# A change to a kernel

A Trainium2 kernel in Tile for eight cores. Each change is traced through the code before it is run; then its result is given, and at the end why.

## The inputs

From the reference program:

~~~python
D_MODEL = 1024
BATCH = 1
SEQ = 1024
DEPTH = 1
DEC_BATCH = 1
DEC_SEQ = 1024
PAST_LEN = 128
HEAD_DIM = 64
HEADS_PER_GROUP = 4
ATTN_PATTERNS = ((128, 1), (512, 4), (2048, 16))
N_ATTN_HEADS = HEADS_PER_GROUP * len(ATTN_PATTERNS)
ATTN_WIDTH = N_ATTN_HEADS * HEAD_DIM
ATTN_OUT_WIDTH = HEADS_PER_GROUP * HEAD_DIM
ROPE_DIM = HEAD_DIM // 4
ROPE_THETA = 500000.0
POOL_WINDOWS = (2, 4, 8, 16)
POOL_WIDTH = D_MODEL // 2
POOL_GROUP = POOL_WIDTH // len(POOL_WINDOWS)
IN_WIDTH = POOL_WIDTH + 3 * ATTN_WIDTH
D_FF = -(-8 * D_MODEL // (3 * 256)) * 256
BLOCK_Q = 64
NORM_EPS = 1e-6
kernel_name = "gated_pool_dilated_attn_encoder"
_drawn_inputs = setup_float32
def setup_float32(seed: int = 0) -> dict:
    key = jax.random.key(0)
    ks = jax.random.split(key, 18)
    f32 = jnp.float32
    def dense(k, shape, fan_in):
        return jax.random.normal(k, shape, f32) * (fan_in ** -0.5)
    def gain(k, shape):
        return 1.0 + 0.05 * jax.random.normal(k, shape, f32)
    return {
        "x_prompt": jax.random.normal(ks[0], (BATCH, SEQ, D_MODEL), f32),
        "x_sample": jax.random.normal(ks[1], (DEC_BATCH, DEC_SEQ, D_MODEL), f32),
        "norm_mix": gain(ks[2], (DEPTH, D_MODEL)),
        "w_in": dense(ks[3], (DEPTH, D_MODEL, IN_WIDTH), D_MODEL),
        "pool_maps": dense(ks[4], (DEPTH, len(POOL_WINDOWS), POOL_GROUP, POOL_GROUP), POOL_GROUP),
        "pool_scale": gain(ks[5], (DEPTH, POOL_WIDTH)),
        "w_up_pool": dense(ks[6], (DEPTH, POOL_WIDTH, D_MODEL), POOL_WIDTH),
        "w_up_attn": dense(ks[7], (DEPTH, ATTN_OUT_WIDTH, D_MODEL), ATTN_OUT_WIDTH),
        "w_gate": dense(ks[8], (DEPTH, D_MODEL, 2 * D_MODEL), D_MODEL),
        "b_gate": 0.02 * jax.random.normal(ks[9], (DEPTH, 2 * D_MODEL), f32),
        "w_out": dense(ks[10], (DEPTH, D_MODEL, D_MODEL), D_MODEL),
        "norm_ffn": gain(ks[11], (DEPTH, D_MODEL)),
        "w_ffn_gate": dense(ks[12], (DEPTH, D_MODEL, D_FF), D_MODEL),
        "w_ffn_up": dense(ks[13], (DEPTH, D_MODEL, D_FF), D_MODEL),
        "w_ffn_down": dense(ks[14], (DEPTH, D_FF, D_MODEL), D_FF),
        "norm_final": gain(ks[15], (D_MODEL,)),
    }
def setup_float32(seed=0):
    import zlib
    import numpy as np
    out = dict(_drawn_inputs(seed))
    spreads = {}
    factors = {'b_gate': 8.0}
    for name, (base, spread) in spreads.items():
        noise = np.random.default_rng([zlib.crc32(name.encode()), seed]).standard_normal(out[name].shape)
        drawn = base * np.exp(spread * noise) if base else spread * noise
        out[name] = __import__('jax').numpy.asarray(drawn.astype(out[name].dtype))
    for name, factor in factors.items():
        out[name] = (out[name] * factor).astype(out[name].dtype)
    return out
def setup_inputs():
    return {k: jnp.asarray(v).astype(jnp.bfloat16) for k, v in setup_float32(0).items()}
~~~

## The kernel

This version passes the check below.

~~~python
import numpy as np
import ml_dtypes
import concourse.bass as bass
from concourse import mybir
from concourse.kernels.custom_comms.mesh import (
    tile_mesh_allgather_device,
    tile_mesh_alltoall_device,
)
BF = mybir.dt.bfloat16
F32 = mybir.dt.float32
ACT = mybir.ActivationFunctionType
ALU = mybir.AluOpType
GROUPS = [list(range(8))]
EPS = 1e-6
NEG = -1e30
def input_shard_spec():
    return {}
def _tables():
    half = 8
    inv = (500000.0 ** (-np.arange(half, dtype=np.float32) / half)).astype(np.float32)
    ang = np.arange(1024, dtype=np.float32)[:, None] * inv[None, :]
    cos, sin = np.cos(ang).T, np.sin(ang).T
    c = np.ones((128, 1024), np.float32)
    s = np.zeros((128, 1024), np.float32)
    rot = np.zeros((128, 128), np.float32)
    for b in (0, 64):
        c[b : b + 8] = cos
        c[b + 8 : b + 16] = cos
        s[b : b + 8] = sin
        s[b + 8 : b + 16] = sin
        for e in range(8):
            rot[b + e + 8, b + e] = -1.0
            rot[b + e, b + e + 8] = 1.0
    q = np.arange(128)[:, None]
    k = np.arange(256)[None, :]
    mid = np.where((k >= q) & (k <= q + 128), 0.0, NEG)
    first = np.where(np.abs(k - q) <= 64, 0.0, NEG)
    last = np.where(np.abs(k - 128 - q) <= 64, 0.0, NEG)
    k2 = np.arange(128)[None, :]
    m2 = np.where((q % 2) == (k2 % 2), 0.0, NEG)
    ident = np.eye(128)
    pos = np.arange(1024)
    icnt = np.zeros((4, 1024), np.float32)
    for i, w in enumerate((2, 4, 8, 16)):
        lo = np.clip(pos - w // 2, 0, 1024)
        hi = np.clip(pos + w // 2, 0, 1024)
        icnt[i] = 1.0 / (hi - lo).astype(np.float32)
    bf = ml_dtypes.bfloat16
    return (
        ident.astype(bf),
        np.concatenate([rot, mid, first, last, m2], axis=1).astype(bf),
        np.concatenate([c, s], axis=1).astype(bf),
        icnt,
    )
def kernel(tc, ins, outs):
    nc = tc.nc
    pid = nc.partition_id()
    E = mybir.EngineType
    with tc.manual_schedule(engines={E.PE, E.SP, E.Activation, E.DVE}):
        _body(tc, nc, pid, ins, outs)
def _body(tc, nc, pid, ins, outs):
    hh = pid & 3
    seq = pid >> 2
    idn_np, pack_np, cs_np, icnt_np = _tables()
    idn_d = nc.inline_tensor(idn_np)
    pack_d = nc.inline_tensor(pack_np)
    cs_d = nc.inline_tensor(cs_np)
    icnt_d = nc.inline_tensor(icnt_np)
    w_in = ins["w_in"][0]
    xs_d = (ins["x_prompt"][0], ins["x_sample"][0])
    with (
        tc.sbuf_pool(name="const", bufs=1) as cp,
        tc.sbuf_pool(name="act", bufs=1) as ap,
        tc.sbuf_pool(name="work", bufs=2) as wp,
        tc.sbuf_pool(name="wring", bufs=1) as rp,
        tc.tile_pool(name="dram", bufs=1, space=bass.MemoryType.DRAM) as dp,
        tc.psum_pool(name="ps", bufs=1) as pp,
    ):
        def bank(tag, dt=F32, shape=(128, 512)):
            return pp.tile(list(shape), dt, name="ps" + tag, tag=tag, bufs=2)
        def wtile(nm):
            return rp.tile([128, 4096], BF, name=nm, tag="wring", bufs=7)
        e_ctx = tc.sbuf_pool(name="early", bufs=1)
        ep = e_ctx.__enter__()
        warm = cp.tile([128, 1], F32, name="warm")
        nc.vector.memset(warm[:], 0.0)
        nc.scalar.activation(warm[:], warm[:], ACT.Exp)
        x_seq = [ep.tile([128, 2, 1024], BF, name=f"x_seq{i}", tag=f"X{i}") for i in range(4)]
        is_a = seq < 1
        is_b = seq > 0
        def load_x(i):
            src = [x[256 * i : 256 * i + 256, :].rearrange("(t p) f -> p t f", p=128) for x in xs_d]
            nc.sync.dma_start(x_seq[i][:], src[0], cond=is_a, bounds_check="skip_entire_dma")
            nc.sync.dma_start(x_seq[i][:], src[1], cond=is_b, bounds_check="skip_entire_dma")
        wqkv = ep.tile([128, 8, 9, 64], BF, name="wqkv", tag="W")
        wq_src = w_in[:, 512:2816].rearrange(
            "(kt p) (t g hd e) -> p kt t g (hd e)", p=128, t=3, g=3, hd=4
        )
        col = hh * 64
        def wq_load(sl, t, g):
            nc.sync.dma_start(wqkv[:, :, sl, :], wq_src[:, :, t, g, bass.ds(col, 64)])
        load_x(0)
        idn = cp.tile([128, 128], BF, name="idn")
        nc.sync.dma_start(idn[:], idn_d[:, :])
        ident = idn[:, 0:128]
        vrow = cp.tile([32, 128], BF, name="vrow")
        nc.sync.dma_start(vrow[0:8, :], ins["norm_mix"][0].rearrange("(m p) -> m p", p=128))
        nc.sync.dma_start(vrow[8:16, :], ins["norm_ffn"][0].rearrange("(m p) -> m p", p=128))
        nc.sync.dma_start(vrow[16:32, :], ins["b_gate"][0].rearrange("(m p) -> m p", p=128))
        load_x(1)
        for g in range(3):
            wq_load(6 + g, 2, g)
        load_x(2)
        load_x(3)
        wq_load(2, 0, 2)
        wq_load(3, 1, 2)
        pack = cp.tile([128, 1024 + 0], BF, name="pack")
        nc.sync.dma_start(pack[:], pack_d[:, :])
        rotm = pack[:, 0:128]
        m_mid, m_first, m_last = (pack[:, 128 + 256 * i : 384 + 256 * i] for i in range(3))
        m2 = pack[:, 896:1024]
        cs = ep.tile([128, 2048], BF, name="cs")
        nc.sync.dma_start(cs[:], cs_d[:, :])
        wq_load(0, 0, 0)
        wq_load(1, 0, 1)
        wq_load(4, 1, 0)
        wq_load(5, 1, 1)
        wpool = ep.tile([128, 8, 128], BF, name="wpool")
        nc.sync.dma_start(
            wpool[:],
            w_in.rearrange("(kt p) c -> p kt c", p=128)[:, :, bass.ds(hh * 128, 128)],
        )
        xo = ap.tile([128, 2, 1024], BF, name="xo")
        for a in range(2):
            nc.sync.dma_start(xo[:, a, :], xs_d[a][bass.ds(pid * 128, 128), :])
        icnt = ep.tile([128, 1024], F32, name="icnt")
        nc.sync.dma_start(icnt[:], icnt_d[bass.ds(hh, 1), :].partition_broadcast(128))
        wg_src = ins["w_gate"][0].rearrange("(kt p) c -> p kt c", p=128)
        wg = []
        def load_wg(i):
            t = wtile("wg")
            nc.sync.dma_start(
                t[:].rearrange("p (kt c) -> p kt c", kt=8), wg_src[:, :, 512 * i : 512 * i + 512]
            )
            wg.append(t)
        load_wg(0)
        pmap = ep.tile([128, 128], BF, name="pmap")
        nc.sync.dma_start(
            pmap[:],
            ins["pool_maps"][0].rearrange("g c d -> (g c) d")[bass.ds(hh * 128, 128), :],
        )
        pscale = cp.tile([128, 1], BF, name="pscale")
        nc.sync.dma_start(
            pscale[:], ins["pool_scale"].rearrange("o (c u) -> (o c) u", u=1)[bass.ds(hh * 128, 128), :]
        )
        load_wg(1)
        load_wg(2)
        load_wg(3)
        wup = wtile("wup")
        nc.sync.dma_start(
            wup[:].rearrange("p (kt c) -> p kt c", kt=4),
            ins["w_up_pool"][0].rearrange("(kt p) c -> p kt c", p=128),
        )
        wua = ap.tile([128, 2, 1024], BF, name="wua")
        nc.sync.dma_start(wua[:], ins["w_up_attn"][0].rearrange("(kt p) c -> p kt c", p=128))
        wo_src = ins["w_out"][0].rearrange("(kt p) c -> p kt c", p=128)
        wo = []
        for i in range(2):
            t = wtile("wo")
            nc.sync.dma_start(
                t[:].rearrange("p (kt c) -> p kt c", kt=8), wo_src[:, :, 512 * i : 512 * i + 512]
            )
            wo.append(t)
        gfin = cp.tile([128, 1024], BF, name="gfin")
        nc.sync.dma_start(gfin[:], ins["norm_final"][:].unsqueeze(0).partition_broadcast(128))
        neghalf = cp.tile([128, 1], F32, name="neghalf")
        nc.gpsimd.memset(neghalf[:], -0.5)
        def rstd(ss_ap):
            v = wp.tile([128, 1], F32, name="rv", tag="rv", bufs=4)
            r = wp.tile([128, 1], F32, name="rr", tag="rr", bufs=4)
            nc.gpsimd.tensor_scalar(v[:], ss_ap, 1.0 / 1024, EPS, op0=ALU.mult, op1=ALU.add)
            nc.gpsimd.tensor_tensor(r[:], v[:], neghalf[:], op=ALU.pow)
            return r
        def sumsq(x_ap, dst):
            junk = wp.tile([128, 1024], BF, name="junk", tag="junk", bufs=2)
            nc.scalar.activation(junk[:, 0 : x_ap.shape[1]], x_ap, ACT.Square, accum_out=dst)
        def diag_of(r):
            d = wp.tile([128, 128], BF, name="diag", tag="diag", bufs=3)
            nc.vector.tensor_scalar(d[:], ident, r[:], None, op0=ALU.mult)
            return d
        def scaled_T(x_ap, d, gT, dst):
            for q in range(2):
                ps = bank("A", F32, (128, 4, 128))
                for kt in range(4):
                    c0 = 128 * (4 * q + kt)
                    nc.tensor.matmul(ps[:, kt, :], lhsT=x_ap[:, c0 : c0 + 128], rhs=d[:], start=True, stop=True)
                nc.vector.tensor_tensor(
                    dst[:, 4 * q : 4 * q + 4, :], ps[:],
                    gT[:, 4 * q : 4 * q + 4].unsqueeze(2).to_broadcast([128, 4, 128]), op=ALU.mult,
                )
        hT = ep.tile([128, 8, 1024], BF, name="hT")
        hO = ap.tile([128, 8, 256], BF, name="hO")
        vtok = ep.tile([128, 8, 3, 64], BF, name="vtok")
        vd = dp.tile([1024, 3, 64], BF, name="vd")
        ss_all = cp.tile([128, 12], F32, name="ss_all")
        gv = cp.tile([128, 32], F32, name="gv")
        gmT, gfT = gv[:, 0:8], gv[:, 8:16]
        bgh = gv[:, 16:32]
        q01 = ep.tile([128, 1024], BF, name="q01")
        k01 = ep.tile([128, 1024], BF, name="k01")
        q2 = ep.tile([64, 1024], BF, name="q2")
        k2 = ep.tile([64, 1024], BF, name="k2")
        def norm_start(i):
            src = x_seq[i // 2][:, i % 2, :] if i < 8 else xo[:, i - 8, :]
            sumsq(src, ss_all[:, i : i + 1])
            return src, diag_of(rstd(ss_all[:, i : i + 1]))
        def vproj(i):
            pv = bank("B")
            for kt in range(8):
                nc.tensor.matmul(
                    pv[:, 0:192], lhsT=hT[:, kt, i * 128 : i * 128 + 128], rhs=wqkv[:, kt, 6:9, :],
                    start=kt == 0, stop=kt == 7,
                )
            nc.scalar.copy(vtok[:, i], pv[:, 0:192].rearrange("p (g e) -> p g e", g=3))
        rope_pending = []
        def qk_mm(hf, c):
            s0 = (0, 4, 2)[c]
            sl = slice(512 * hf, 512 * hf + 512)
            ps = bank("M")
            for kt in range(8):
                nc.tensor.matmul(
                    ps[:], lhsT=wqkv[:, kt, s0 : s0 + 2, :].rearrange("p a e -> p (a e)"), rhs=hT[:, kt, sl],
                    start=kt == 0, stop=kt == 7,
                )
            qb = ep.tile([128, 512], BF, name="qb", tag="qb", bufs=2)
            nc.scalar.copy(qb[:], ps[:])
            rope_pending.append((hf, c, qb))
        def rope():
            hf, c, qb = rope_pending.pop(0)
            sl = slice(512 * hf, 512 * hf + 512)
            pr = bank("C")
            nc.tensor.matmul(pr[:], lhsT=rotm, rhs=qb[:], start=True, stop=True)
            t1 = ep.tile([128, 512], BF, name="t1", tag="t1", bufs=2)
            t2 = ep.tile([128, 512], BF, name="t2", tag="t2", bufs=2)
            nc.gpsimd.tensor_tensor(t1[:], qb[:], cs[:, sl], op=ALU.mult)
            nc.vector.tensor_tensor(t2[:], pr[:], cs[:, 1024 + 512 * hf : 1536 + 512 * hf], op=ALU.mult)
            if c == 2:
                nc.vector.tensor_tensor(q2[:, sl], t1[0:64], t2[0:64], op=ALU.add)
                nc.vector.tensor_tensor(k2[:, sl], t1[64:128], t2[64:128], op=ALU.add)
            else:
                nc.vector.tensor_tensor((q01, k01)[c][:, sl], t1[:], t2[:], op=ALU.add)
        vflat = vd[:].rearrange("n g e -> n (g e)")
        def vstore(hf):
            nc.gpsimd.dma_start(
                vflat[512 * hf : 512 * hf + 512, :].rearrange("(t p) c -> p t c", p=128),
                vtok[:, 4 * hf : 4 * hf + 4].rearrange("p t g e -> p t (g e)"),
            )
        st = norm_start(0)
        gps = bank("B", BF, (128, 1024))
        nc.tensor.transpose(gps[:, 0:32], vrow[:], ident[0:32, 0:32])
        nc.vector.tensor_copy(gv[:, 0:16], gps[:, 0:16])
        nc.vector.tensor_scalar(bgh, gps[:, 16:32], 0.5, None, op0=ALU.mult)
        after = {
            5: [lambda: qk_mm(0, 2)],
            6: [rope, lambda: qk_mm(0, 0)],
            7: [rope, lambda: qk_mm(0, 1)],
        }
        for i in range(8):
            src, d = st
            if i < 7:
                st = norm_start(i + 1)
            scaled_T(src, d, gmT, hT[:, :, i * 128 : i * 128 + 128])
            if i > 0:
                vproj(i - 1)
            if i == 4:
                vstore(0)
            for fn in after.get(i, ()):
                fn()
        st = norm_start(8)
        rope()
        vproj(7)
        vstore(1)
        v0 = ep.tile([128, 7, 64], BF, name="v0")
        nc.gpsimd.tensor_copy(v0[0:64], vtok[64:128, 0:7, 0, :])
        nc.gpsimd.tensor_copy(v0[64:128], vtok[0:64, 1:8, 0, :])
        v1 = ep.tile([128, 4, 2, 64], BF, name="v1")
        for b in range(2):
            nc.gpsimd.dma_start(
                v1[:, :, b, :], vd[512 * b : 512 * b + 512, 1, :].rearrange("(p r) e -> p r e", r=4)
            )
        v2 = ep.tile([128, 8, 64], BF, name="v2")
        nc.gpsimd.dma_start(v2[:], vd[:, 2, :].rearrange("(i c) e -> i c e", c=8))
        qk_mm(1, 2)
        src, d = st
        scaled_T(src, d, gmT, hO[:, :, 0:128])
        st = norm_start(9)
        rope()
        qk_mm(1, 0)
        src, d = st
        scaled_T(src, d, gmT, hO[:, :, 128:256])
        rope()
        qk_mm(1, 1)
        u = ep.tile([128, 1024], F32, name="u", tag="X1")
        ones = ep.tile([128, 512], BF, name="ones")
        nc.gpsimd.memset(ones[:], 1.0)
        cum = ep.tile([128, 1048], F32, name="cum", tag="X0")
        nc.gpsimd.memset(cum[:, 0:9], 0.0)
        pscale_f = cp.tile([128, 1], F32, name="pscale_f")
        nc.gpsimd.tensor_copy(pscale_f[:], pscale[:])
        def pool_mm(hf):
            ps = bank("M")
            for kt in range(8):
                nc.tensor.matmul(
                    ps[:], lhsT=wpool[:, kt, :], rhs=hT[:, kt, 512 * hf : 512 * hf + 512],
                    start=kt == 0, stop=kt == 7,
                )
            nc.scalar.copy(u[:, 512 * hf : 512 * hf + 512], ps[:])
        def pool_scan(hf):
            nc.vector.tensor_tensor_scan(
                cum[:, 9 + 512 * hf : 521 + 512 * hf], ones[:], u[:, 512 * hf : 512 * hf + 512],
                initial=0.0 if hf == 0 else cum[:, 520:521], op0=ALU.mult, op1=ALU.add,
            )
        pool_mm(0)
        rope()
        pool_mm(1)
        pool_scan(0)
        pool_scan(1)
        nc.gpsimd.tensor_copy(cum[:, 1033:1041], cum[:, 1032:1033].to_broadcast([128, 8]))
        w2 = nc.s_assert_within(
            ((hh & 1) + 1) * (((hh >> 1) * 3) + 1), 1, 8,
            skip_runtime_bounds_check_because="a power of two picked by two bits of the core index",
        )
        w2c = nc.s_assert_within(8 - w2, 0, 7, skip_runtime_bounds_check_because="w2 is 1 to 8")
        df = ep.tile([128, 1024], F32, name="df", tag="X2")
        pooled = ep.tile([128, 1024], BF, name="pooled")
        nc.gpsimd.tensor_tensor(
            df[:], cum[:, bass.ds(w2 + 8, 1024)], cum[:, bass.ds(w2c, 1024)], op=ALU.subtract
        )
        nc.gpsimd.tensor_tensor(df[:], df[:], icnt[:], op=ALU.mult)
        nc.gpsimd.tensor_tensor(pooled[:], df[:], u[:], op=ALU.subtract)
        mixp = ep.tile([128, 8, 128], BF, name="mixp")
        def pool_map(hf):
            ps = bank("M")
            nc.tensor.matmul(ps[:], lhsT=pmap[:], rhs=pooled[:, 512 * hf : 512 * hf + 512], start=True, stop=True)
            nc.scalar.activation(
                mixp[:, 4 * hf : 4 * hf + 4, :].rearrange("p t c -> p (t c)"), ps[:], ACT.Copy, scale=pscale_f[:]
            )
        th = ap.tile([128, 16, 256], BF, name="th")
        ga = ap.tile([128, 8, 256], BF, name="ga")
        pmx = ap.tile([128, 8, 128], BF, name="pmx")
        def gate(m):
            wv = wg[m // 4][:].rearrange("p (kt c) -> p kt c", kt=8)
            ps = bank("M")
            for kt in range(8):
                nc.tensor.matmul(
                    ps[:, 0:256], lhsT=wv[:, kt, 128 * (m % 4) : 128 * (m % 4) + 128], rhs=hO[:, kt, :],
                    start=kt == 0, stop=kt == 7,
                )
            nc.scalar.activation(th[:, m, :], ps[:, 0:256], ACT.Tanh, bias=bgh[:, m : m + 1], scale=0.5)
        def a_up(m):
            wupv = wup[:].rearrange("p (kt c) -> p kt c", kt=4)
            pmv = pmx[:].rearrange("p (a g) t -> p g a t", a=2)
            ps = bank("M")
            for kt in range(4):
                nc.tensor.matmul(
                    ps[:, 0:256], lhsT=wupv[:, kt, 128 * m : 128 * m + 128], rhs=pmv[:, kt],
                    start=kt == 0, stop=kt == 3,
                )
            nc.vector.scalar_tensor_tensor(
                ga[:, m, :], th[:, m, :], 1.0, ps[:, 0:256], op0=ALU.add, op1=ALU.mult
            )
        og = [ep.tile([128, 8, 66], F32, name=f"og{g}") for g in range(3)]
        jobs = []
        q2v = q2[:].rearrange("e (i c) -> e c i", c=8)
        k2v = k2[:].rearrange("e (i c) -> e c i", c=8)
        for c in range(8):
            jobs.append((2, c, q2v[:, c], k2v[:, c], m2, [v2[:, c, :]]))
        q1v = q01[64:128, :].rearrange("e (j r) -> e r j", r=4)
        k1v = k01[64:128, :].rearrange("e (j r) -> e r j", r=4)
        for r in range(4):
            for b in range(2):
                jobs.append(
                    (1, r * 2 + b, q1v[:, r, 128 * b : 128 * b + 128], k1v[:, r, :], (m_first, m_last)[b],
                     [v1[:, r, 0, :], v1[:, r, 1, :]])
                )
        for i in range(8):
            q_ap = q01[0:64, 128 * i : 128 * i + 128]
            if i == 0:
                jobs.append((0, i, q_ap, k01[0:64, 0:256], m_first, [vtok[:, 0, 0, :], vtok[:, 1, 0, :]]))
            elif i == 7:
                jobs.append((0, i, q_ap, k01[0:64, 768:1024], m_last, [vtok[:, 6, 0, :], vtok[:, 7, 0, :]]))
            else:
                jobs.append(
                    (0, i, q_ap, k01[0:64, 128 * i - 64 : 128 * i + 192], m_mid, [v0[:, i - 1, :], v0[:, i, :]])
                )
        pes, pTs = {}, {}
        po_now = [None]
        def at_S(j):
            g, t, q_ap, k_ap, mask, _ = jobs[j]
            n = mask.shape[1]
            ps = bank("B")
            nc.tensor.matmul(ps[:, 0:n], lhsT=q_ap, rhs=k_ap, start=True, stop=True)
            sm = ep.tile([128, 256], F32, name="sm", tag="sm", bufs=3)
            nm = og[g][:, t, 65:66]
            nc.vector.tensor_tensor_reduce(
                sm[:, 0:n], ps[:, 0:n], mask, scale=-0.125, scalar=1e38, op0=ALU.add, op1=ALU.min, accum_out=nm
            )
            pe = ep.tile([128, 256], BF, name="pe", tag="pe", bufs=3)
            nc.scalar.activation(
                pe[:, 0:n], sm[:, 0:n], ACT.Exp, bias=nm, scale=-1.0, accum_out=og[g][:, t, 64:65]
            )
            pes[j] = pe
        def at_T(j):
            n = len(jobs[j][5])
            pe = pes.pop(j)
            tp = bank("A", BF, (128, 8, 128))
            for i in range(n):
                nc.tensor.transpose(tp[:, i, :], pe[:, 128 * i : 128 * i + 128], ident)
            pT = ep.tile([128, 2, 128], BF, name="pT", tag="pT", bufs=3)
            nc.vector.tensor_copy(pT[:, 0:n, :], tp[:, 0:n, :])
            pTs[j] = pT
        def at_AV(j):
            g, t, _, _, _, vs = jobs[j]
            pT = pTs.pop(j)
            if j % 4 == 0:
                po_now[0] = bank("C", F32, (128, 4, 64))
            po = po_now[0]
            for i, v in enumerate(vs):
                nc.tensor.matmul(po[:, j % 4, :], lhsT=pT[:, i, :], rhs=v, start=i == 0, stop=i == len(vs) - 1)
            if j % 4 == 3:
                nc.scalar.copy(og[g][:, t - 3 : t + 1, 0:64], po[:])
        scr = [None, dp.tile([1024, 66], F32, name="scr1"), dp.tile([1024, 66], F32, name="scr2")]
        tg = [og[0], ep.tile([128, 8, 66], F32, name="t1g"), ep.tile([128, 8, 66], F32, name="t2g")]
        def to_tokens(g):
            if g == 2:
                nc.gpsimd.dma_start(scr[2][:].rearrange("(i c) e -> i c e", c=8), og[2][:])
            else:
                s1v = scr[1][:].rearrange("(b p r) e -> p r b e", b=2, r=4)
                o1v = og[1][:].rearrange("p (r b) e -> p r b e", b=2)
                for b in range(2):
                    nc.gpsimd.dma_start(s1v[:, :, b, :], o1v[:, :, b, :])
            nc.gpsimd.dma_start(tg[g][:], scr[g][:].rearrange("(t p) e -> p t e", p=128))
        m12 = ep.tile([128, 8, 66], F32, name="m12")
        def combine(eng, xs, out_nm, out_den, out_o, n, last):
            nc.vector.tensor_tensor(out_nm, xs[0][2], xs[1][2], op=ALU.min)
            w = wp.tile([128, 2, 8], F32, name="cw", tag="cw", bufs=2)
            for i in range(2):
                eng.tensor_tensor(w[:, i, 0:n], out_nm, xs[i][2], op=ALU.subtract)
            nc.scalar.activation(w[:, :, 0:n], w[:, :, 0:n], ACT.Exp)
            dd = wp.tile([128, 2, 8], F32, name="cd", tag="cd", bufs=2)
            for i in range(2):
                eng.tensor_tensor(dd[:, i, 0:n], w[:, i, 0:n], xs[i][1], op=ALU.mult)
            eng.tensor_tensor(out_den, dd[:, 0, 0:n], dd[:, 1, 0:n], op=ALU.add)
            if last:
                nc.vector.reciprocal(out_den, out_den)
                for i in range(2):
                    eng.tensor_tensor(w[:, i, 0:n], w[:, i, 0:n], out_den, op=ALU.mult)
            big = ep.tile([128, 2, 8, 64], F32, name="big", tag="big", bufs=2)
            for i in range(2):
                eng.tensor_tensor(
                    big[:, i, 0:n], xs[i][0], w[:, i, 0:n].unsqueeze(2).to_broadcast([128, n, 64]), op=ALU.mult
                )
            eng.tensor_tensor(out_o, big[:, 0, 0:n], big[:, 1, 0:n], op=ALU.add)
        def parts_of(t, lo, hi):
            return (t[:, lo:hi, 0:64], t[:, lo:hi, 64], t[:, lo:hi, 65])
        mrg = ep.tile([128, 8, 64], BF, name="mrg")
        fin = ep.tile([128, 2, 8], F32, name="fin")
        def pre_merge():
            combine(
                nc.gpsimd, [parts_of(tg[1], 0, 8), parts_of(tg[2], 0, 8)],
                m12[:, :, 65], m12[:, :, 64], m12[:, :, 0:64], 8, False,
            )
        def merge(hf):
            lo, hi = 4 * hf, 4 * hf + 4
            combine(
                nc.vector, [parts_of(tg[0], lo, hi), parts_of(m12, lo, hi)],
                fin[:, 0, lo:hi], fin[:, 1, lo:hi], mrg[:, lo:hi, :], 4, True,
            )
        gates = list(range(16))
        NJ = len(jobs)
        fill = {}
        for j in range(NJ + 3):
            if j < NJ:
                at_S(j)
            if 0 <= j - 2 < NJ:
                at_T(j - 2)
            if 0 <= j - 3 < NJ:
                at_AV(j - 3)
            if j == 10:
                to_tokens(2)
            if j == 18:
                to_tokens(1)
            if j == 3:
                pool_map(0)
            elif j == 4:
                pool_map(1)
                tile_mesh_alltoall_device(tc, pmx[:], mixp[:], replica_groups=GROUPS)
            elif j % 3 != 2 and len(gates) > 2:
                gate(gates.pop(0))
            if j == NJ:
                pre_merge()
        merge(0)
        merge(1)
        mrv = ap.tile([128, 8, 64], BF, name="mrv")
        tile_mesh_alltoall_device(tc, mrv[:], mrg[:], replica_groups=GROUPS)
        e_ctx.__exit__(None, None, None)
        l_ctx = tc.sbuf_pool(name="late", bufs=1, reuse_waits="tile")
        lp = l_ctx.__enter__()
        fg_src = ins["w_ffn_gate"][0].rearrange("(kt p) c -> p kt c", p=128)
        fu_src = ins["w_ffn_up"][0].rearrange("(kt p) c -> p kt c", p=128)
        fgu = []
        for j in range(11):
            t = wtile("fgu")
            tv = t[:].rearrange("p (u kt c) -> p u kt c", u=2, kt=8)
            nc.sync.dma_start(tv[:, 0], fg_src[:, :, 256 * j : 256 * j + 256])
            nc.sync.dma_start(tv[:, 1], fu_src[:, :, 256 * j : 256 * j + 256])
            fgu.append(tv)
        fd_src = ins["w_ffn_down"][0].rearrange("(ft p) c -> p ft c", p=128)
        fd = []
        for j in range(6):
            n = 4 if j < 5 else 2
            t = lp.tile([128, n, 1024], BF, name=f"fd{j}")
            nc.sync.dma_start(t[:], fd_src[:, 4 * j : 4 * j + n, :])
            fd.append(t)
        for m in gates:
            gate(m)
        for m in range(8):
            a_up(m)
        mT = ap.tile([128, 2, 256], BF, name="mT")
        tp = bank("A", BF, (128, 8, 128))
        for a in range(2):
            for kt in range(2):
                nc.tensor.transpose(
                    tp[:, kt * 2 + a, :],
                    mrv[:, 4 * a + 2 * kt : 4 * a + 2 * kt + 2, :].rearrange("p s e -> p (s e)"),
                    ident,
                )
        nc.vector.tensor_copy(mT[:].rearrange("p k t -> p (k t)"), tp[:, 0:4, :].rearrange("p a t -> p (a t)"))
        mixT = lp.tile([128, 8, 256], BF, name="mixT")
        for m in range(8):
            ps = bank("MC"[m % 2])
            for kt in range(2):
                nc.tensor.matmul(
                    ps[:, 0:256], lhsT=wua[:, kt, 128 * m : 128 * m + 128], rhs=mT[:, kt, :],
                    start=kt == 0, stop=kt == 1,
                )
            gb = wp.tile([128, 256], BF, name="gb", tag="gb", bufs=3)
            nc.vector.scalar_tensor_tensor(
                gb[:], th[:, 8 + m, :], 1.0, ps[:, 0:256], op0=ALU.add, op1=ALU.mult
            )
            nc.vector.tensor_tensor(mixT[:, m, :], gb[:], ga[:, m, :], op=ALU.add)
        x2 = lp.tile([128, 2, 1024], F32, name="x2")
        x2b = lp.tile([128, 2, 1024], BF, name="x2b")
        h2T = lp.tile([128, 8, 256], BF, name="h2T")
        sf = cp.tile([128, 2, 3], F32, name="sf")
        dg = []
        for a in range(2):
            for hf in range(2):
                ps = bank("MC"[hf])
                wv = wo[hf][:].rearrange("p (kt c) -> p kt c", kt=8)
                for kt in range(8):
                    nc.tensor.matmul(
                        ps[:], lhsT=mixT[:, kt, 128 * a : 128 * a + 128], rhs=wv[:, kt, :],
                        start=kt == 0, stop=kt == 7,
                    )
                sl = slice(512 * hf, 512 * hf + 512)
                nc.vector.scalar_tensor_tensor(
                    x2[:, a, sl], ps[:], 0.5, xo[:, a, sl], op0=ALU.mult, op1=ALU.add
                )
                nc.gpsimd.tensor_copy(x2b[:, a, sl], x2[:, a, sl])
                sumsq(x2[:, a, sl], sf[:, a, hf : hf + 1])
            nc.vector.tensor_tensor(sf[:, a, 2:3], sf[:, a, 0:1], sf[:, a, 1:2], op=ALU.add)
            dg.append(diag_of(rstd(sf[:, a, 2:3])))
        actT = lp.tile([128, 22, 256], BF, name="actT")
        def ffn_block(f, t0, t1):
            n = t1 - t0
            tv = fgu[f // 2]
            cl = slice(128 * (f % 2), 128 * (f % 2) + 128)
            pg = bank("MC"[f % 2])
            for w in range(2):
                for kt in range(8):
                    nc.tensor.matmul(
                        pg[:, 256 * w : 256 * w + n], lhsT=tv[:, w, kt, cl], rhs=h2T[:, kt, t0:t1],
                        start=kt == 0, stop=kt == 7,
                    )
            sg = wp.tile([128, 256], BF, name="sg", tag="sg", bufs=3)
            nc.scalar.activation(sg[:, 0:n], pg[:, 0:n], ACT.Silu)
            nc.vector.tensor_tensor(actT[:, f, t0:t1], pg[:, 256 : 256 + n], sg[:, 0:n], op=ALU.mult)
        scaled_T(x2b[:, 0, :], dg[0], gfT, h2T[:, :, 0:128])
        for f in range(3):
            ffn_block(f, 0, 128)
        scaled_T(x2b[:, 1, :], dg[1], gfT, h2T[:, :, 128:256])
        for f in range(3):
            ffn_block(f, 128, 256)
        for f in range(3, 22):
            ffn_block(f, 0, 256)
        for a in range(2):
            x3 = lp.tile([128, 1024], F32, name="x3", tag="x3", bufs=1)
            xg = lp.tile([128, 1024], F32, name="xg", tag="xg", bufs=1)
            y = wp.tile([128, 1024], BF, name="y", tag="y", bufs=2)
            s3 = wp.tile([128, 3], F32, name="s3", tag="s3", bufs=2)
            for hf in range(2):
                ps = bank("MC"[hf])
                for f in range(22):
                    nc.tensor.matmul(
                        ps[:], lhsT=actT[:, f, 128 * a : 128 * a + 128],
                        rhs=fd[f // 4][:, f % 4, 512 * hf : 512 * hf + 512],
                        start=f == 0, stop=f == 21,
                    )
                sl = slice(512 * hf, 512 * hf + 512)
                nc.vector.tensor_tensor(x3[:, sl], ps[:], x2[:, a, sl], op=ALU.add)
                sumsq(x3[:, sl], s3[:, hf : hf + 1])
                nc.gpsimd.tensor_tensor(xg[:, sl], x3[:, sl], gfin[:, sl], op=ALU.mult)
            nc.vector.tensor_tensor(s3[:, 2:3], s3[:, 0:1], s3[:, 1:2], op=ALU.add)
            r = rstd(s3[:, 2:3])
            nc.scalar.activation(y[:, 0:512], xg[:, 0:512], ACT.Copy, scale=r[:])
            nc.vector.tensor_scalar(y[:, 512:1024], xg[:, 512:1024], r[:], None, op0=ALU.mult)
            for hf in range(2):
                sl = slice(512 * hf, 512 * hf + 512)
                every = wtile("every")
                ev = every[:].rearrange("p (r f) -> p r f", r=8)
                tile_mesh_allgather_device(tc, ev, y[:, sl], "R p f -> S p R f", replica_groups=GROUPS)
                nc.sync.dma_start(
                    outs[a][0].rearrange("(r p) f -> p r f", p=128)[:, :, sl], ev,
                    cond=pid < 1, bounds_check="skip_entire_dma",
                )
        l_ctx.__exit__(None, None, None)
~~~

## The check

Each version is built for the chip and then run in the instruction-level simulator with its race detector on. The run must end, and the outputs must be finite and agree with the reference within bounds. A version can fail by a data race, a semaphore race, a deadlock, NaN or inf, wrong values, a read of memory that it has not written, or a refusal by the build. The simulator fills memory that was never written with NaN and refuses most reads of bytes that still belong to an earlier tile. Tile gives a tile its slot at its first write; tiles of one tag take their slots in the order in which the code first writes them, while other ready work may be reordered; a deadlock over slots is found when the kernel is built.

## Change 1, to the kernel above

~~~diff
--- before.py
+++ after.py
@@ -84,66 +84,54 @@
         ep = e_ctx.__enter__()
         warm = cp.tile([128, 1], F32, name="warm")
         nc.vector.memset(warm[:], 0.0)
-        nc.scalar.activation(warm[:], warm[:], ACT.Exp)
         x_seq = [ep.tile([128, 2, 1024], BF, name=f"x_seq{i}", tag=f"X{i}") for i in range(4)]
-        is_a = seq < 1
-        is_b = seq > 0
-        def load_x(i):
-            src = [x[256 * i : 256 * i + 256, :].rearrange("(t p) f -> p t f", p=128) for x in xs_d]
-            nc.sync.dma_start(x_seq[i][:], src[0], cond=is_a, bounds_check="skip_entire_dma")
-            nc.sync.dma_start(x_seq[i][:], src[1], cond=is_b, bounds_check="skip_entire_dma")
+        def load_x(x):
+            for i in range(4):
+                nc.sync.dma_start(x_seq[i][:], x[256 * i : 256 * i + 256, :].rearrange("(t p) f -> p t f", p=128))
+        with tc.If(seq < 1) as arm:
+            load_x(xs_d[0])
+        with arm.Else():
+            load_x(xs_d[1])
         wqkv = ep.tile([128, 8, 9, 64], BF, name="wqkv", tag="W")
         wq_src = w_in[:, 512:2816].rearrange(
             "(kt p) (t g hd e) -> p kt t g (hd e)", p=128, t=3, g=3, hd=4
         )
         col = hh * 64
-        def wq_load(sl, t, g):
-            nc.sync.dma_start(wqkv[:, :, sl, :], wq_src[:, :, t, g, bass.ds(col, 64)])
-        load_x(0)
+        def wq_load(eng, sl, t, g):
+            eng.dma_start(wqkv[:, :, sl, :], wq_src[:, :, t, g, bass.ds(col, 64)])
         idn = cp.tile([128, 128], BF, name="idn")
-        nc.sync.dma_start(idn[:], idn_d[:, :])
+        nc.scalar.dma_start(idn[:], idn_d[:, :])
         ident = idn[:, 0:128]
         vrow = cp.tile([32, 128], BF, name="vrow")
-        nc.sync.dma_start(vrow[0:8, :], ins["norm_mix"][0].rearrange("(m p) -> m p", p=128))
-        nc.sync.dma_start(vrow[8:16, :], ins["norm_ffn"][0].rearrange("(m p) -> m p", p=128))
-        nc.sync.dma_start(vrow[16:32, :], ins["b_gate"][0].rearrange("(m p) -> m p", p=128))
-        load_x(1)
+        nc.scalar.dma_start(vrow[0:8, :], ins["norm_mix"][0].rearrange("(m p) -> m p", p=128))
         for g in range(3):
-            wq_load(6 + g, 2, g)
-        load_x(2)
-        load_x(3)
-        wq_load(2, 0, 2)
-        wq_load(3, 1, 2)
-        pack = cp.tile([128, 1024 + 0], BF, name="pack")
+            wq_load(nc.scalar, 6 + g, 2, g)
+        nc.scalar.dma_start(vrow[8:16, :], ins["norm_ffn"][0].rearrange("(m p) -> m p", p=128))
+        nc.scalar.dma_start(vrow[16:32, :], ins["b_gate"][0].rearrange("(m p) -> m p", p=128))
+        nc.scalar.activation(warm[:], warm[:], ACT.Exp)
+        wq_load(nc.sync, 2, 0, 2)
+        wq_load(nc.sync, 3, 1, 2)
+        pack = cp.tile([128, 1024], BF, name="pack")
         nc.sync.dma_start(pack[:], pack_d[:, :])
         rotm = pack[:, 0:128]
         m_mid, m_first, m_last = (pack[:, 128 + 256 * i : 384 + 256 * i] for i in range(3))
         m2 = pack[:, 896:1024]
         cs = ep.tile([128, 2048], BF, name="cs")
         nc.sync.dma_start(cs[:], cs_d[:, :])
-        wq_load(0, 0, 0)
-        wq_load(1, 0, 1)
-        wq_load(4, 1, 0)
-        wq_load(5, 1, 1)
+        wq_load(nc.sync, 0, 0, 0)
+        wq_load(nc.sync, 1, 0, 1)
+        wq_load(nc.sync, 4, 1, 0)
+        wq_load(nc.sync, 5, 1, 1)
+        xo = ap.tile([128, 2, 1024], BF, name="xo")
+        for a in range(2):
+            nc.sync.dma_start(xo[:, a, :], xs_d[a][bass.ds(pid * 128, 128), :])
         wpool = ep.tile([128, 8, 128], BF, name="wpool")
         nc.sync.dma_start(
             wpool[:],
             w_in.rearrange("(kt p) c -> p kt c", p=128)[:, :, bass.ds(hh * 128, 128)],
         )
-        xo = ap.tile([128, 2, 1024], BF, name="xo")
-        for a in range(2):
-            nc.sync.dma_start(xo[:, a, :], xs_d[a][bass.ds(pid * 128, 128), :])
         icnt = ep.tile([128, 1024], F32, name="icnt")
         nc.sync.dma_start(icnt[:], icnt_d[bass.ds(hh, 1), :].partition_broadcast(128))
-        wg_src = ins["w_gate"][0].rearrange("(kt p) c -> p kt c", p=128)
-        wg = []
-        def load_wg(i):
-            t = wtile("wg")
-            nc.sync.dma_start(
-                t[:].rearrange("p (kt c) -> p kt c", kt=8), wg_src[:, :, 512 * i : 512 * i + 512]
-            )
-            wg.append(t)
-        load_wg(0)
         pmap = ep.tile([128, 128], BF, name="pmap")
         nc.sync.dma_start(
             pmap[:],
@@ -153,26 +141,25 @@
         nc.sync.dma_start(
             pscale[:], ins["pool_scale"].rearrange("o (c u) -> (o c) u", u=1)[bass.ds(hh * 128, 128), :]
         )
-        load_wg(1)
-        load_wg(2)
-        load_wg(3)
-        wup = wtile("wup")
-        nc.sync.dma_start(
-            wup[:].rearrange("p (kt c) -> p kt c", kt=4),
-            ins["w_up_pool"][0].rearrange("(kt p) c -> p kt c", p=128),
-        )
-        wua = ap.tile([128, 2, 1024], BF, name="wua")
-        nc.sync.dma_start(wua[:], ins["w_up_attn"][0].rearrange("(kt p) c -> p kt c", p=128))
+        wg_src = ins["w_gate"][0].rearrange("(kt p) c -> p kt c", p=128)
+        wg, wo = [], []
+        def load_wg(i):
+            t = wtile("wg")
+            nc.sync.dma_start(
+                t[:].rearrange("p (kt c) -> p kt c", kt=8), wg_src[:, :, 512 * i : 512 * i + 512]
+            )
+            wg.append(t)
         wo_src = ins["w_out"][0].rearrange("(kt p) c -> p kt c", p=128)
-        wo = []
-        for i in range(2):
+        def load_wo(i):
             t = wtile("wo")
             nc.sync.dma_start(
                 t[:].rearrange("p (kt c) -> p kt c", kt=8), wo_src[:, :, 512 * i : 512 * i + 512]
             )
             wo.append(t)
+        wua = ap.tile([128, 2, 1024], BF, name="wua")
         gfin = cp.tile([128, 1024], BF, name="gfin")
-        nc.sync.dma_start(gfin[:], ins["norm_final"][:].unsqueeze(0).partition_broadcast(128))
+        load_wg(0)
+        load_wg(1)
         neghalf = cp.tile([128, 1], F32, name="neghalf")
         nc.gpsimd.memset(neghalf[:], -0.5)
         def rstd(ss_ap):
@@ -242,7 +229,7 @@
             nc.tensor.matmul(pr[:], lhsT=rotm, rhs=qb[:], start=True, stop=True)
             t1 = ep.tile([128, 512], BF, name="t1", tag="t1", bufs=2)
             t2 = ep.tile([128, 512], BF, name="t2", tag="t2", bufs=2)
-            nc.gpsimd.tensor_tensor(t1[:], qb[:], cs[:, sl], op=ALU.mult)
+            nc.vector.tensor_tensor(t1[:], qb[:], cs[:, sl], op=ALU.mult)
             nc.vector.tensor_tensor(t2[:], pr[:], cs[:, 1024 + 512 * hf : 1536 + 512 * hf], op=ALU.mult)
             if c == 2:
                 nc.vector.tensor_tensor(q2[:, sl], t1[0:64], t2[0:64], op=ALU.add)
@@ -251,11 +238,13 @@
                 nc.vector.tensor_tensor((q01, k01)[c][:, sl], t1[:], t2[:], op=ALU.add)
         vflat = vd[:].rearrange("n g e -> n (g e)")
         def vstore(hf):
-            nc.gpsimd.dma_start(
+            nc.sync.dma_start(
                 vflat[512 * hf : 512 * hf + 512, :].rearrange("(t p) c -> p t c", p=128),
                 vtok[:, 4 * hf : 4 * hf + 4].rearrange("p t g e -> p t (g e)"),
             )
-        st = norm_start(0)
+        ones = ep.tile([128, 512], BF, name="ones")
+        nc.gpsimd.memset(ones[:], 1.0)
+        st = [norm_start(0), norm_start(1)]
         gps = bank("B", BF, (128, 1024))
         nc.tensor.transpose(gps[:, 0:32], vrow[:], ident[0:32, 0:32])
         nc.vector.tensor_copy(gv[:, 0:16], gps[:, 0:16])
@@ -266,45 +255,46 @@
             7: [rope, lambda: qk_mm(0, 1)],
         }
         for i in range(8):
-            src, d = st
-            if i < 7:
-                st = norm_start(i + 1)
+            src, d = st.pop(0)
             scaled_T(src, d, gmT, hT[:, :, i * 128 : i * 128 + 128])
+            st.append(norm_start(i + 2))
             if i > 0:
                 vproj(i - 1)
             if i == 4:
                 vstore(0)
+                load_wg(2)
             for fn in after.get(i, ()):
                 fn()
-        st = norm_start(8)
-        rope()
         vproj(7)
         vstore(1)
         v0 = ep.tile([128, 7, 64], BF, name="v0")
         nc.gpsimd.tensor_copy(v0[0:64], vtok[64:128, 0:7, 0, :])
         nc.gpsimd.tensor_copy(v0[64:128], vtok[0:64, 1:8, 0, :])
+        v2 = ep.tile([128, 8, 64], BF, name="v2")
+        nc.sync.dma_start(v2[:], vd[:, 2, :].rearrange("(i c) e -> i c e", c=8))
         v1 = ep.tile([128, 4, 2, 64], BF, name="v1")
         for b in range(2):
-            nc.gpsimd.dma_start(
+            nc.sync.dma_start(
                 v1[:, :, b, :], vd[512 * b : 512 * b + 512, 1, :].rearrange("(p r) e -> p r e", r=4)
             )
-        v2 = ep.tile([128, 8, 64], BF, name="v2")
-        nc.gpsimd.dma_start(v2[:], vd[:, 2, :].rearrange("(i c) e -> i c e", c=8))
+        load_wg(3)
+        wup = wtile("wup")
+        nc.sync.dma_start(
+            wup[:].rearrange("p (kt c) -> p kt c", kt=4),
+            ins["w_up_pool"][0].rearrange("(kt p) c -> p kt c", p=128),
+        )
         qk_mm(1, 2)
-        src, d = st
+        rope()
+        src, d = st.pop(0)
         scaled_T(src, d, gmT, hO[:, :, 0:128])
-        st = norm_start(9)
+        qk_mm(1, 0)
         rope()
-        qk_mm(1, 0)
-        src, d = st
+        src, d = st.pop(0)
         scaled_T(src, d, gmT, hO[:, :, 128:256])
-        rope()
         qk_mm(1, 1)
         u = ep.tile([128, 1024], F32, name="u", tag="X1")
-        ones = ep.tile([128, 512], BF, name="ones")
-        nc.gpsimd.memset(ones[:], 1.0)
         cum = ep.tile([128, 1048], F32, name="cum", tag="X0")
-        nc.gpsimd.memset(cum[:, 0:9], 0.0)
+        nc.vector.memset(cum[:, 0:9], 0.0)
         pscale_f = cp.tile([128, 1], F32, name="pscale_f")
         nc.gpsimd.tensor_copy(pscale_f[:], pscale[:])
         def pool_mm(hf):
@@ -322,10 +312,11 @@
             )
         pool_mm(0)
         rope()
+        rope()
         pool_mm(1)
         pool_scan(0)
         pool_scan(1)
-        nc.gpsimd.tensor_copy(cum[:, 1033:1041], cum[:, 1032:1033].to_broadcast([128, 8]))
+        nc.vector.tensor_copy(cum[:, 1033:1041], cum[:, 1032:1033].to_broadcast([128, 8]))
         w2 = nc.s_assert_within(
             ((hh & 1) + 1) * (((hh >> 1) * 3) + 1), 1, 8,
             skip_runtime_bounds_check_because="a power of two picked by two bits of the core index",
@@ -333,11 +324,11 @@
         w2c = nc.s_assert_within(8 - w2, 0, 7, skip_runtime_bounds_check_because="w2 is 1 to 8")
         df = ep.tile([128, 1024], F32, name="df", tag="X2")
         pooled = ep.tile([128, 1024], BF, name="pooled")
-        nc.gpsimd.tensor_tensor(
+        nc.vector.tensor_tensor(
             df[:], cum[:, bass.ds(w2 + 8, 1024)], cum[:, bass.ds(w2c, 1024)], op=ALU.subtract
         )
-        nc.gpsimd.tensor_tensor(df[:], df[:], icnt[:], op=ALU.mult)
-        nc.gpsimd.tensor_tensor(pooled[:], df[:], u[:], op=ALU.subtract)
+        nc.vector.tensor_tensor(df[:], df[:], icnt[:], op=ALU.mult)
+        nc.vector.tensor_tensor(pooled[:], df[:], u[:], op=ALU.subtract)
         mixp = ep.tile([128, 8, 128], BF, name="mixp")
         def pool_map(hf):
             ps = bank("M")
@@ -433,13 +424,13 @@
         tg = [og[0], ep.tile([128, 8, 66], F32, name="t1g"), ep.tile([128, 8, 66], F32, name="t2g")]
         def to_tokens(g):
             if g == 2:
-                nc.gpsimd.dma_start(scr[2][:].rearrange("(i c) e -> i c e", c=8), og[2][:])
+                nc.sync.dma_start(scr[2][:].rearrange("(i c) e -> i c e", c=8), og[2][:])
             else:
                 s1v = scr[1][:].rearrange("(b p r) e -> p r b e", b=2, r=4)
                 o1v = og[1][:].rearrange("p (r b) e -> p r b e", b=2)
                 for b in range(2):
-                    nc.gpsimd.dma_start(s1v[:, :, b, :], o1v[:, :, b, :])
-            nc.gpsimd.dma_start(tg[g][:], scr[g][:].rearrange("(t p) e -> p t e", p=128))
+                    nc.sync.dma_start(s1v[:, :, b, :], o1v[:, :, b, :])
+            nc.sync.dma_start(tg[g][:], scr[g][:].rearrange("(t p) e -> p t e", p=128))
         m12 = ep.tile([128, 8, 66], F32, name="m12")
         def combine(eng, xs, out_nm, out_den, out_o, n, last):
             nc.vector.tensor_tensor(out_nm, xs[0][2], xs[1][2], op=ALU.min)
@@ -487,12 +478,16 @@
             if 0 <= j - 3 < NJ:
                 at_AV(j - 3)
             if j == 10:
+                nc.sync.dma_start(wua[:], ins["w_up_attn"][0].rearrange("(kt p) c -> p kt c", p=128))
                 to_tokens(2)
+                load_wo(0)
             if j == 18:
                 to_tokens(1)
-            if j == 3:
+                load_wo(1)
+                nc.sync.dma_start(gfin[:], ins["norm_final"][:].unsqueeze(0).partition_broadcast(128))
+            if j == 7:
                 pool_map(0)
-            elif j == 4:
+            elif j == 8:
                 pool_map(1)
                 tile_mesh_alltoall_device(tc, pmx[:], mixp[:], replica_groups=GROUPS)
             elif j % 3 != 2 and len(gates) > 2:
@@ -509,7 +504,7 @@
         fg_src = ins["w_ffn_gate"][0].rearrange("(kt p) c -> p kt c", p=128)
         fu_src = ins["w_ffn_up"][0].rearrange("(kt p) c -> p kt c", p=128)
         fgu = []
-        for j in range(11):
+        def load_fgu(j):
             t = wtile("fgu")
             tv = t[:].rearrange("p (u kt c) -> p u kt c", u=2, kt=8)
             nc.sync.dma_start(tv[:, 0], fg_src[:, :, 256 * j : 256 * j + 256])
@@ -517,11 +512,8 @@
             fgu.append(tv)
         fd_src = ins["w_ffn_down"][0].rearrange("(ft p) c -> p ft c", p=128)
         fd = []
-        for j in range(6):
-            n = 4 if j < 5 else 2
-            t = lp.tile([128, n, 1024], BF, name=f"fd{j}")
-            nc.sync.dma_start(t[:], fd_src[:, 4 * j : 4 * j + n, :])
-            fd.append(t)
+        load_fgu(0)
+        load_fgu(1)
         for m in gates:
             gate(m)
         for m in range(8):
@@ -536,6 +528,13 @@
                     ident,
                 )
         nc.vector.tensor_copy(mT[:].rearrange("p k t -> p (k t)"), tp[:, 0:4, :].rearrange("p a t -> p (a t)"))
+        for j in range(2, 11):
+            load_fgu(j)
+        for j in range(6):
+            n = 4 if j < 5 else 2
+            t = lp.tile([128, n, 1024], BF, name=f"fd{j}")
+            nc.sync.dma_start(t[:], fd_src[:, 4 * j : 4 * j + n, :])
+            fd.append(t)
         mixT = lp.tile([128, 8, 256], BF, name="mixT")
         for m in range(8):
             ps = bank("MC"[m % 2])
@@ -554,23 +553,37 @@
         h2T = lp.tile([128, 8, 256], BF, name="h2T")
         sf = cp.tile([128, 2, 3], F32, name="sf")
         dg = []
-        for a in range(2):
-            for hf in range(2):
-                ps = bank("MC"[hf])
-                wv = wo[hf][:].rearrange("p (kt c) -> p kt c", kt=8)
-                for kt in range(8):
-                    nc.tensor.matmul(
-                        ps[:], lhsT=mixT[:, kt, 128 * a : 128 * a + 128], rhs=wv[:, kt, :],
-                        start=kt == 0, stop=kt == 7,
-                    )
-                sl = slice(512 * hf, 512 * hf + 512)
+        def w_out(a, hf, kts, ps):
+            wv = wo[hf][:].rearrange("p (kt c) -> p kt c", kt=8)
+            for kt in kts:
+                nc.tensor.matmul(
+                    ps[:], lhsT=mixT[:, kt, 128 * a : 128 * a + 128], rhs=wv[:, kt, :],
+                    start=kt == 0, stop=kt == 7,
+                )
+        def resid(a, hf, ps):
+            sl = slice(512 * hf, 512 * hf + 512)
+            for dst in (x2b, x2):
                 nc.vector.scalar_tensor_tensor(
-                    x2[:, a, sl], ps[:], 0.5, xo[:, a, sl], op0=ALU.mult, op1=ALU.add
-                )
-                nc.gpsimd.tensor_copy(x2b[:, a, sl], x2[:, a, sl])
-                sumsq(x2[:, a, sl], sf[:, a, hf : hf + 1])
-            nc.vector.tensor_tensor(sf[:, a, 2:3], sf[:, a, 0:1], sf[:, a, 1:2], op=ALU.add)
+                    dst[:, a, sl], ps[:], 0.5, xo[:, a, sl], op0=ALU.mult, op1=ALU.add
+                )
+            sumsq(x2b[:, a, sl], sf[:, a, hf : hf + 1])
+        def norm2(a):
+            nc.gpsimd.tensor_tensor(sf[:, a, 2:3], sf[:, a, 0:1], sf[:, a, 1:2], op=ALU.add)
             dg.append(diag_of(rstd(sf[:, a, 2:3])))
+        for hf in range(2):
+            ps = bank("MC"[hf])
+            w_out(0, hf, range(8), ps)
+            resid(0, hf, ps)
+        norm2(0)
+        ps = bank("M")
+        w_out(1, 0, range(8), ps)
+        resid(1, 0, ps)
+        ps = bank("C")
+        w_out(1, 1, range(4), ps)
+        scaled_T(x2b[:, 0, :], dg[0], gfT, h2T[:, :, 0:128])
+        w_out(1, 1, range(4, 8), ps)
+        resid(1, 1, ps)
+        norm2(1)
         actT = lp.tile([128, 22, 256], BF, name="actT")
         def ffn_block(f, t0, t1):
             n = t1 - t0
@@ -586,13 +599,13 @@
             sg = wp.tile([128, 256], BF, name="sg", tag="sg", bufs=3)
             nc.scalar.activation(sg[:, 0:n], pg[:, 0:n], ACT.Silu)
             nc.vector.tensor_tensor(actT[:, f, t0:t1], pg[:, 256 : 256 + n], sg[:, 0:n], op=ALU.mult)
-        scaled_T(x2b[:, 0, :], dg[0], gfT, h2T[:, :, 0:128])
-        for f in range(3):
+        for f in range(4):
+            if f == 3:
+                scaled_T(x2b[:, 1, :], dg[1], gfT, h2T[:, :, 128:256])
             ffn_block(f, 0, 128)
-        scaled_T(x2b[:, 1, :], dg[1], gfT, h2T[:, :, 128:256])
-        for f in range(3):
+        for f in range(4):
             ffn_block(f, 128, 256)
-        for f in range(3, 22):
+        for f in range(4, 22):
             ffn_block(f, 0, 256)
         for a in range(2):
             x3 = lp.tile([128, 1024], F32, name="x3", tag="x3", bufs=1)
~~~

### Trace

1. Hunks in order.
 - `x_seq` loads go from predicated DMAs to `tc.If`/`Else`.
 - `idn`, `vrow` and V columns of `wqkv` move to the ACT queue; warm `Exp` follows them.
 - `xo`, `wg`, `wup`, `wua`, `wo`, `gfin` loads are reordered or postponed (`wg`, `wup`, `wo`: tag `wring`, 7 slots).
 - Rope's `t1`, the `cum` edges and the pool difference move from Pool to DVE.
 - `vstore`, `v1`, `v2`, `to_tokens` move to SP.
 - `st` becomes a two-deep list; `rope` calls shift.
 - `pool_map` and the first all-to-all move to j = 7, 8.
 - `fgu`/`fd` loads are split around the gates and `mT`.
 - w_out is regrouped with `scaled_T` inside it; FFN goes from three to four split blocks.

2. The conditional load. `with tc.If(seq < 1) as arm:` writes all four `x_seq` tiles from `xs_d[0]`; `arm.Else()` directly follows and writes them from `xs_d[1]`. Could a core leave a tile unwritten? `seq = pid >> 2` is 0 or 1, so exactly one arm runs, and each arm covers i = 0..3, rows 256i to 256i+255. The tiles are declared outside, and the first reader, `norm_start(0)`, comes after both arms. Both arms hold only SP DMAs. How the builder balances waits over the untaken arm is not printed; the shape is the ordinary one for a conditional.

3. ACT queue. DMAs from ACT are HWDGE according to the Trainium skill's DMA page, and these are plain copies without a cast, so legal. The pieces of `vrow` cover 0:8, 8:16, 16:32, all 32 rows that `nc.tensor.transpose(gps[:, 0:32], vrow[:], ...)` reads. `wqkv` slots: ACT writes 6, 7, 8; SP writes 2, 3, 0, 1, 4, 5. All nine are written before `vproj(0)` or `qk_mm(0, 2)`. `warm` still has its memset before the `Exp`.

4. The `st` list. Start: entries 0, 1. Trip 0 pops 0, runs `scaled_T`, appends 2. Trip 4 pops 4, appends 6. Trip 7 pops 7, appends 9. Left: 8, 9, popped for `hO[:, :, 0:128]` and `hO[:, :, 128:256]`; their sources are `xo[:, 0]` and `xo[:, 1]`, loaded earlier. Does `diag` with 3 slots suffice? When d(i+2) is written, d(i)'s matmuls are already issued and only d(i+1) is pending. The fourth diag needs d0's slot, whose readers precede it. `rr` has 4 slots and each is consumed at once by `diag_of`.

5. Rope. `after` issues qk(0,2), then rope/qk(0,0), then rope/qk(0,1): pending (0,1) after the loop. qk(1,2) makes two pending; rope takes (0,1). qk(1,0), rope takes (1,2). qk(1,1) leaves (1,0), (1,1), taken by the two ropes around `pool_mm`. Six produced, six consumed. `qb` has 2 slots: at qk(1,2) the live ones are (0,1) and the new one; at qk(1,1), (1,0) and the new one. Never a third. The two adjacent ropes take two `C` banks, exactly `bufs=2`, each freed by its `t2`. All q/k halves precede `at_S(0)`.

6. Pool branch on DVE. `cum` (tag X0, 4192 B a partition) is first written by `nc.vector.memset(cum[:, 0:9], 0.0)`, after `x_seq0`'s readers in trips 0 and 1. `ones` is set earlier on Pool. Reads reach w2 + 8 + 1024 = 1040 at most; columns 0:9, 9:1033 and 1033:1041 are all written. All operands are SBUF from partition 0, so no quadrant mismatch; results feed DVE again under tracked dependencies. The registers `w2`, `w2c` are now used by DVE and come from `pid` expressions, as other engines' offsets do.

7. V and token stores on SP. `vstore(0)` at i = 4 follows `vproj(3)`, so vtok 0..3 exist; `vstore(1)` follows `vproj(7)`. Two DMAs on one queue are not ordered by the queue, says the Trainium skill's DMA page; is `v2`'s read of `vd` ordered? `vd` is a DRAM pool tile, so the dependency is tracked and waited for. The same holds for `scr`. At j = 10, `at_AV(7)` has just copied `og[2]` 4:8; at j = 18, `at_AV(15)` did `og[1]`. Columns 64 and 65 came from `at_S`.

8. Does SP block something it must feed? At `vstore(0)` SP waits for ACT copies that depend on PE and on `hT`, fed by loads issued earlier. `load_wg(2)` and wg3 come before the gates that need them, and wup before `a_up`: gate 8 (wg2) is reached about j = 13. `wua`, wo and gfin at j = 10 and 18 have their readers after the loop.

9. Gates. Calls at j = 0, 1, 3, 4, 6, 9, 10, 12, ...: 18 values of j have j % 3 != 2, minus j = 7, gives 17, at least the 14 wanted; 14 and 15 remain for `for m in gates`. `pool_map` at 7, 8 uses `M` and writes both halves of `mixp` before the all-to-all.

10. The ring. First writes: wg0..3, wup, wo0, wo1 fill 7 slots. fgu0 and fgu1 take wg0, wg1, whose gates 0..7 are issued. After `mT`, fgu2, 3, 4 take wg2, wg3, wup: gates 14, 15 and `a_up` are issued already. fgu5, 6 wait for wo0, wo1, read by w_out later in the text. Is that a cycle? w_out needs `mixT`, from `mT`, `th`, `ga`, `wua`; none waits for a load behind fgu5 on SP. fgu7 takes fgu0, freed after blocks 0, 1 in both halves; fgu8 needs 2, 3; fgu9 needs 4, 5; fgu10 needs 6, 7. These use fgu0..3 only. `fd` follows on SP and is needed only after block 21. The `every` tiles come last. No cycle.

11. w_out. Banks: M (0,0), C (0,1), M (1,0), C (1,1). The (1,1) group stays open over `scaled_T`, which uses tag A; a clear touches only its own bank by the PSUM page of the Trainium skill, so C's bits stand. kt 0..3 then 4..7, start at 0 and stop at 7, reading `wo[1]`. `resid` reads `ps` twice on DVE, into x2b and x2, before any reuse. `sumsq` on x2b bf16 gives a small rounding only, with an fp32 accumulator. `norm2` on Pool touches SBUF only; its diag precedes its `scaled_T`.

12. FFN coverage: f = 0..3 columns 0:128, then 128:256, f = 4..21 whole. `scaled_T` for a = 1 at f = 3 precedes every 128:256 use. `actT` is complete.

13. Weighing. Tile set and sizes are unchanged, so space does not move. Riskiest is the conditional load, closed by the two complete arms and readers outside; next the SP queue blocked on fgu5, closed by w_out needing nothing behind it. No fault was found; the forecast is that the version passes.

Verdict before the run: it passes the check (chance of passing: 82 in 100).

### Result

The version passed the check.

## Why change 1 passed

A near version read memory that it had not written, or went out of bounds:

~~~text
concourse.bass_interp.WorkerFailure: Worker process crashed during simulation: 1 (exit code 1), 2 (exit code 1), 3 (exit code 1), 4 (exit code 1), 5 (exit code 1), 6 (exit code 1), 7 (exit code 1), 8 (exit code 1)
Worker 1 raised RuntimeError: Attempt to read data for sbuf tensor k01_199 (id: 32) accessed memory that's partially uninitialized
(The other workers' errors are in this exception's `raised`, and on stderr.)
~~~

From that version to this one:

~~~diff
--- before.py
+++ after.py
@@ -313,4 +313,5 @@
         pool_mm(0)
         rope()
+        rope()
         pool_mm(1)
         pool_scan(0)
~~~

The easiest place to break was the count of `rope()` calls. The change drops the `rope()` after the token loop and moves others, while `qk_mm` still appends six entries to `rope_pending`: (0,2), (0,0), (0,1), (1,2), (1,0), (1,1). Six calls now pop them: two through `after`, one after `qk_mm(1, 2)`, one after `qk_mm(1, 0)`, and two after `pool_mm(0)`. Each pop takes the oldest entry through `rope_pending.pop(0)`, so the last call handles (1,1) and writes `k01[:, 512:1024]`.

The near version has only one `rope()` after `pool_mm(0)`, five in all, so (1,1) stays in the list and Python raises nothing. Half of `k01` is never written. The run's message, "sbuf tensor k01_199 ... partially uninitialized", names that tensor and fits a half left unwritten, though it does not say which columns. The first job in code order to read it is job 8, where `k1v[:, r, :]` with r = 0 takes every fourth of the 1024 columns of `k01[64:128, :]`, in both halves; the message does not name the reader. The eight jobs before it use `q2` and `k2`, whose halves are both written.

The rule comes from the code (one `rope` per `qk_mm`, first in, first out) and the check's refusal of unwritten reads.

The trace in hindsight. The forecast was right. Step 5 decided it: "Six produced, six consumed" recounts correctly, as does its order of pops, ending with (1,0) and (1,1). The last step, though, ranked the conditional load and the SP queue as the main risks, while the near run broke at the rope count that step 5 had closed. Step 2 left the waits across the untaken arm of `tc.If` open as not printed; the pass settles that for the checker, not for a chip. The pass also agrees with step 10's finding of no slot cycle in the ring.

To carry over. When a change moves calls that drain a Python-side queue, count appends against pops over the whole program and name the entry handled last, because a missing pop raises nothing in Python and leaves its tile half unwritten.
